# A change to a kernel

A Trainium2 kernel in Tile. Each change is traced through the code before it is run; then its result is given, and at the end why.

## The inputs

From the reference program:

~~~python
D_MODEL = 1024
BATCH = 1
SEQ = 2048
DEPTH = 1
CHUNK = 64
D_MIX = 2 * D_MODEL
SSD_WIDTH = D_MIX // 2
SSD_HEAD_DIM = 64
SSD_HEADS = SSD_WIDTH // SSD_HEAD_DIM
SSD_GROUPS = 2
SSD_STATE = 128
SSD_CONV = 4
SSD_XBC = SSD_WIDTH + 2 * SSD_GROUPS * SSD_STATE
ML_WIDTH = D_MIX - SSD_WIDTH
ML_HEADS = 8
ML_HEAD_DIM = ML_WIDTH // ML_HEADS
ML_CONV = 4
IN_COLS = (SSD_WIDTH + SSD_XBC + SSD_HEADS) + (4 * ML_WIDTH + 2 * ML_HEADS)
MOE_GROUPS = 4
EXPERTS_PER_GROUP = 8
N_EXPERTS = MOE_GROUPS * EXPERTS_PER_GROUP
TOP_K = 2
D_EXPERT = D_MODEL // 2
EPS = 1e-6
STAB_INIT = -1e30
kernel_name = "hybrid_ssd_mlstm_hiermoe_block"
_drawn_inputs = setup_inputs
def setup_inputs(seed: int = 0) -> dict:
    key = jax.random.key(seed)
    ks = jax.random.split(key, 26)
    nrm = lambda k, s, sc: jax.random.normal(k, s, jnp.float32) * sc
    dt0 = jnp.exp(jax.random.uniform(ks[6], (DEPTH, SSD_HEADS), jnp.float32, math.log(1e-3), math.log(1e-1)))
    return {
        "x": jax.random.normal(ks[0], (BATCH, SEQ, D_MODEL), jnp.float32),
        "norm1_w": 1.0 + nrm(ks[1], (DEPTH, D_MODEL), 0.02),
        "w_in": nrm(ks[2], (DEPTH, D_MODEL, IN_COLS), D_MODEL ** -0.5),
        "ssd_conv_w": nrm(ks[3], (DEPTH, SSD_CONV, SSD_XBC), SSD_CONV ** -0.5),
        "ssd_conv_b": nrm(ks[4], (DEPTH, SSD_XBC), 0.02),
        "ssd_dt_bias": dt0 + jnp.log(-jnp.expm1(-dt0)),
        "ssd_a_log": jnp.log(jax.random.uniform(ks[5], (DEPTH, SSD_HEADS), jnp.float32, 1.0, 16.0)),
        "ssd_d": 1.0 + nrm(ks[7], (DEPTH, SSD_HEADS), 0.1),
        "ssd_norm_w": 1.0 + nrm(ks[8], (DEPTH, SSD_WIDTH), 0.02),
        "ml_conv_w": nrm(ks[9], (DEPTH, ML_CONV, 2 * ML_WIDTH), ML_CONV ** -0.5),
        "ml_conv_b": nrm(ks[10], (DEPTH, 2 * ML_WIDTH), 0.02),
        "ml_i_bias": nrm(ks[11], (DEPTH, ML_HEADS), 0.1),
        "ml_f_bias": 3.0 + 3.0 * jax.random.uniform(ks[12], (DEPTH, ML_HEADS), jnp.float32),
        "ml_norm_w": 1.0 + nrm(ks[13], (DEPTH, ML_WIDTH), 0.02),
        "w_out": nrm(ks[14], (DEPTH, D_MIX, D_MODEL), D_MIX ** -0.5),
        "norm2_w": 1.0 + nrm(ks[15], (DEPTH, D_MODEL), 0.02),
        "router_g_w": nrm(ks[16], (DEPTH, D_MODEL, MOE_GROUPS), D_MODEL ** -0.5),
        "router_g_b": nrm(ks[17], (DEPTH, MOE_GROUPS), 0.01),
        "router_e_w": nrm(ks[18], (DEPTH, D_MODEL, N_EXPERTS), D_MODEL ** -0.5),
        "router_e_b": nrm(ks[19], (DEPTH, N_EXPERTS), 0.01),
        "exp_w_gate": nrm(ks[20], (DEPTH, N_EXPERTS, D_MODEL, D_EXPERT), D_MODEL ** -0.5),
        "exp_w_up": nrm(ks[21], (DEPTH, N_EXPERTS, D_MODEL, D_EXPERT), D_MODEL ** -0.5),
        "exp_w_down": nrm(ks[22], (DEPTH, N_EXPERTS, D_EXPERT, D_MODEL), D_EXPERT ** -0.5),
        "norm_f_w": 1.0 + nrm(ks[23], (D_MODEL,), 0.02),
    }
def setup_inputs(seed=0):
    import zlib
    import numpy as np
    out = dict(_drawn_inputs(seed))
    spreads = {}
    factors = {'ssd_norm_w': 10.332,
     'ml_conv_b': 4.011,
     'ml_i_bias': 64.0,
     'ml_norm_w': 16.059,
     'router_g_b': 28.155,
     'router_e_b': 19.045,
     'norm_f_w': 8.469,
     'norm2_w': 4.923}
    for name, (base, spread) in spreads.items():
        noise = np.random.default_rng([zlib.crc32(name.encode()), seed]).standard_normal(out[name].shape)
        drawn = base * np.exp(spread * noise) if base else spread * noise
        out[name] = __import__('jax').numpy.asarray(drawn.astype(out[name].dtype))
    for name, factor in factors.items():
        out[name] = (out[name] * factor).astype(out[name].dtype)
    return out
~~~

## The kernel

This version passes the check below. Parts that the changes do not touch are left out, as marked.

~~~python
# ... lines 1 to 5 stand in the diff
from concourse._compat import with_exitstack
F32 = mybir.dt.float32
F32R = mybir.dt.float32r
I32 = mybir.dt.int32
U32 = mybir.dt.uint32
AF = mybir.ActivationFunctionType
OP = mybir.AluOpType
PSUM = bass.MemoryType.PSUM
DRAM = bass.MemoryType.DRAM
D = 1024
S = 2048
T = 512
NB = S // T
L = 128
NC = T // L
KD = D // 128
SH = 16
MH = 8
NE = 32
NG = 4
FE = 512
EPS = 1e-6
# ... lines 28 to 37 stand in the diff
@with_exitstack
def hybrid_block_kernel(ctx, tc, x, norm1_w, w_in, ssd_conv_w, ssd_conv_b, ssd_dt_bias, ssd_a_log,
                        ssd_d, ssd_norm_w, ml_conv_w, ml_conv_b, ml_i_bias, ml_f_bias, ml_norm_w,
                        w_out, norm2_w, router_g_w, router_g_b, router_e_w, router_e_b,
                        exp_w_gate, exp_w_up, exp_w_down, norm_f_w, out, nblk=NB, dbg=None):
    nc = tc.nc
    V, A, G, PE = nc.vector, nc.scalar, nc.gpsimd, nc.tensor
    dbg = dbg or {}
    consts = ctx.enter_context(tc.tile_pool(name="consts", bufs=1))
    dram = ctx.enter_context(tc.tile_pool(name="dram", bufs=1, space=DRAM))
    x1d = dram.tile([S, D], F32, name="x1d")
    rx, mx = ExitStack(), ExitStack()
    rt = rx.enter_context(tc.tile_pool(name="rt", bufs=1, side="right"))
    ps_s = ctx.enter_context(tc.tile_pool(name="ps_s", bufs=2, space=PSUM))
# ... lines 52 to 58 stand in the diff
    tmp = mx.enter_context(tc.tile_pool(name="tmp", bufs=2))
    ps_acc = mx.enter_context(tc.tile_pool(name="ps_acc", bufs=4, space=PSUM))
    def sc(shape, name):
        return ps_s.tile(shape, F32, name=name, tag="sc")
    def x_load(b):
        xt = []
# ... lines 65 to 70 left out
    x0 = x_load(0)
    it = tmp.tile([128, 128], I32, name="it", tag="ta")
    G.iota(it, pattern=[[1, 128]], base=0, channel_multiplier=-1)
    ident = consts.tile([128, 128], F32, name="ident")
    V.tensor_scalar(ident, it, 0.0, None, op0=OP.is_equal)
    tri = consts.tile([128, 128], F32, name="tri")
    V.tensor_scalar(tri, it, 0.0, None, op0=OP.is_ge)
# ... lines 78 to 87 left out
    V.tensor_scalar(tris, it, 0.0, None, op0=OP.is_gt)
    eio = consts.tile([128, NE], F32, name="eio")
    G.iota(eio, pattern=[[1, NE]], base=0, channel_multiplier=0, allow_small_or_imprecise_dtypes=True)
    gio = consts.tile([128, NE], F32, name="gio")
    G.iota(gio, pattern=[[1, NG], [0, NE // NG]], base=0, channel_multiplier=0,
           allow_small_or_imprecise_dtypes=True)
    tio = consts.tile([128, S // 128], F32, name="tio")
    G.iota(tio, pattern=[[128, S // 128]], base=0, channel_multiplier=1, allow_small_or_imprecise_dtypes=True)
# ... lines 96 to 99 left out
    pcol = consts.tile([128, 172], F32, name="pcol")
# ... lines 101 to 103 left out
    wg = consts.tile([128, KD, 64], F32R, name="wg")
    selg = consts.tile([64, 32], F32, name="selg")
    V.tensor_tensor(selg, ident[0:64, 0:32], ident[0:64, 32:64], op=OP.add)
    wr = consts.tile([128, KD, 36], F32, name="wr")
# ... lines 108 to 114 stand in the diff
            G.dma_start(rows[r:r + n, j, :], src)
        prow(CW_S, ssd_conv_w.rearrange("k (t p) -> (k t) p", p=128), 48)
        prow(CW_M, ml_conv_w.rearrange("k (t p) -> (k t) p", p=128), 64)
        prow(CB_S, ssd_conv_b.rearrange("o (t p) -> (o t) p", p=128), 12)
        prow(CB_M, ml_conv_b.rearrange("o (t p) -> (o t) p", p=128), 16)
        prow(N1, norm1_w.rearrange("o (t p) -> (o t) p", p=128), 8)
        prow(NS, ssd_norm_w.rearrange("o (t p) -> (o t) p", p=128), 8)
        prow(NM, ml_norm_w.rearrange("o (t p) -> (o t) p", p=128), 8)
# ... lines 123 to 156 left out
        V.tensor_scalar(s, v.bitcast(I32), 1, None, op0=OP.arith_shift_right)
# ... lines 158 to 166 left out
    G.memset(hist, 0.0)
    st = pers.tile([128, 2, T], F32, name="st")
    G.memset(st, 0.0)
    cst = pers.tile([128, MH, 129], F32, name="cst")
# ... lines 171 to 177 stand in the diff
    br2 = pers.tile([64, T], F32R, name="br2")
    V.tensor_copy(br2, zro[0:64])
    def split(hi, lo, src, w=None):
        if w is None:
            A.copy(hi, src)
            V.tensor_tensor(lo, src, hi.bitcast(F32), op=OP.subtract)
# ... lines 184 to 194 stand in the diff
                sw = None if scale is None else pcol[:, scale + 2 * kp + k:scale + 2 * kp + k + 1]
                split(hi, lo, raw[:, k, :], sw)
# ... lines 197 to 203 stand in the diff
            two = [next(ps), next(ps)]
            for i in range(4):
                s = slice(i * 128, i * 128 + 128)
                for k, whi, wlo in two:
                    shi, slo = src(k)
                    for n, (a, b) in enumerate(((shi, whi), (slo, whi), (shi, wlo))):
                        f = k == 0 and n == 0
                        e = k == nk - 1 and n == 2
                        if kind == "c":
# ... lines 213 to 243 stand in the diff
        V.tensor_scalar(sst, sst, 1.0 / D, EPS, op0=OP.mult, op1=OP.add)
        rsqrt(gcol, rst, sst, 4)
        for i in range(4):
            if i % 2:
                V.tensor_scalar(xt[i], xt[i], rst[:, i:i + 1], None, op0=OP.mult)
            else:
                A.activation(xt[i], xt[i], AF.Copy, scale=rst[:, i:i + 1])
            for q in range(2):
                tp = sc([128, 4, 128], "tp")
# ... lines 253 to 271 stand in the diff
        V.tensor_copy(sa[:, :, 0:16], gg[:, :, 0:16])
        V.tensor_scalar(sa[:, :, 16:24], gg[:, :, 24:32], -1.0, None, op0=OP.mult)
        sy = rt.tile([128, NC, 24], F32, name="sy")
        V.scalar_tensor_tensor(sy, sa, -1.0, sa, op0=OP.mult, op1=OP.max)
        A.activation(sy, sy, AF.Exp, scale=-1.0)
        sd = rt.tile([128, NC, 24], F32, name="sd")
        V.tensor_scalar(sd, sy, 2.0, None, op0=OP.add)
        V.reciprocal(sd, sd)
        V.tensor_tensor(sy, sy, sd, op=OP.mult)
        V.tensor_tensor(sd, sy, sy, op=OP.mult)
        sq = rt.tile([128, NC, 24], F32, name="sq")
        V.tensor_scalar(sq, sd, 1.0 / 17, None, op0=OP.mult)
        for d in (15, 13, 11, 9, 7, 5, 3):
            V.scalar_tensor_tensor(sq, sq, 1.0 / d, sd, op0=OP.add, op1=OP.mult)
        V.scalar_tensor_tensor(sq, sq, 1.0, sy, op0=OP.add, op1=OP.mult)
        V.tensor_scalar(sa, sa, 0.0, None, op0=OP.max)
        dt = gcol.tile([128, NC, 24], F32, name="dt")
# ... lines 289 to 300 stand in the diff
        eacs = gcol.tile([128, NC, SH], F32, name="eacs")
        A.activation(eacs, cum[:, :, 0:16], AF.Exp)
        etot = gcol.tile([128, NC, SH], F32, name="etot")
        A.activation(etot, tot[:, :, 0:16], AF.Exp)
        dec = gcol.tile([128, NC, SH], F32, name="dec")
        V.tensor_tensor(dec, tot[:, :, 0:16], cum[:, :, 0:16], op=OP.subtract)
        A.activation(dec, dec, AF.Exp)
        vs = gcol.tile([128, NC, MH], F32, name="vs")
        V.tensor_tensor(vs, gg[:, :, 16:24], cum[:, :, 16:24], op=OP.subtract)
        def to_rows(src, n, name):
            r = sc([n, T], name)
            for c in range(NC):
                PE.transpose(r[:, c * L:c * L + L], src[:, c, :], ident)
            return r
        def split_rows(dst, at, n, src):
# ... lines 316 to 327 stand in the diff
        V.tensor_tensor(ir.rearrange("h (c l) -> h c l", l=L), ur.rearrange("h (c l) -> h c l", l=L),
                        bc(mr[:, 0:T:L, None], [8, NC, L]), op=OP.add)
# ... lines 330 to 349 stand in the diff
                PE.transpose(tp[:, k, :], x1[:, i, (4 * n + k) * 128:(4 * n + k) * 128 + 128], ident)
            xT = alloc([128, 4, 128], F32, name="xT", tag="m", bufs=3)
# ... lines 352 to 357 stand in the diff
            V.tensor_tensor(r["l0"], r["l0"], pl, op=OP.add)
    def route(b, r):
        sq = rt.tile([128, 4], F32, name="rsq")
# ... lines 361 to 363 left out
        V.tensor_tensor(sq, r["s2"][:, :, 0], r["s2"][:, :, 1], op=OP.add)
        V.tensor_scalar(sq, sq, 1.0 / D, EPS, op0=OP.mult, op1=OP.add)
# ... lines 366 to 379 left out
        V.tensor_reduce(pg, ge, axis=mybir.AxisListType.X, op=OP.add)
        V.reciprocal(pg, pg)
        em = rt.tile([128, 4, NE], F32, name="em", tag="em")
        V.tensor_tensor(em, bc(gio[:, None, :], [128, 4, NE]), bc(gi[:, :, None], [128, 4, NE]), op=OP.is_equal)
# ... lines 384 to 388 left out
        ei = rt.tile([128, 4, 2], F32, name="ei")
        V.tensor_copy(ei, ix8[:, :, 0:2])
# ... lines 391 to 397 stand in the diff
        V.tensor_tensor(gt[:, :, 0], sm, pg, op=OP.mult)
        V.tensor_tensor(gt[:, :, 1], gt[:, :, 0], ex, op=OP.mult)
        oh = rt.tile([128, 2, 4, NE], F32, name="oh")
        for n in range(2):
            V.tensor_tensor(oh[:, n], bc(eio[:, None, :], [128, 4, NE]), bc(ei[:, :, n:n + 1], [128, 4, NE]),
                            op=OP.is_equal)
        ob = rt.tile([128, 4, NE], F32, name="ob", tag="em")
# ... lines 405 to 418 left out
        sl = rt.tile([128, 4, 2], I32, name="sl")
        V.scalar_tensor_tensor(sl, ei, float(S), rk, op0=OP.mult, op1=OP.add)
        tk = tio[:, 4 * b:4 * b + 4]
        key = rt.tile([128, 4, 2], F32, name="key")
        V.tensor_scalar(key, rk, 256.0, float(NE), op0=OP.is_ge, op1=OP.mult)
        V.tensor_tensor(key, key, ei, op=OP.add)
        en = rt.tile([128, 4, 2, 8], I32, name="ent")
# ... lines 426 to 430 left out
        last = V.tensor_copy(ef[:, :, 1, 5], ef[:, :, 0, 4])
        V.tensor_copy(en[:, :, :, 0], bc(tk[:, :, None], [128, 4, 2]))
        V.tensor_copy(ef[:, :, :, 2], gt)
        V.tensor_copy(ef[:, :, :, 3], bc(r2[:, :, None], [128, 4, 2]))
        if b == nblk - 1:
            pc = sc([1, NE], "pcnt")
            PE.matmul(pc, ones[:, 0:1], ohs, start=True, stop=True)
# ... lines 438 to 444 stand in the diff
        for o in scat[1:]:
# ... lines 446 to 451 stand in the diff
                mybir.DependencyClass.Sync, mybir.DependencyReason.DATA), reason="the lists")
    scat, todo = [], []
    def moe(x1, rs):
        me = ExitStack()
        wr_ = me.enter_context(tc.tile_pool(name="m_raw", bufs=RAW, reuse_waits="tile"))
        wk = me.enter_context(tc.tile_pool(name="m_w", bufs=WK, reuse_waits="tile"))
        pa = me.enter_context(tc.tile_pool(name="m_pa", bufs=4, space=PSUM, reuse_waits="tile"))
        seq = [i % NG * (NE // NG) + i // NG for i in range(NE)]
        def piece(raw, col, sub):
            hi = wk.tile([128, T], F32R, name="hi", tag="hi")
            lo = wk.tile([128, T], F32R, name="lo", tag="lo")
            if col is not None:
                w = pcol[:, N2 + col:N2 + col + 1]
                A.activation(hi, raw, AF.Copy, scale=w)
                V.scalar_tensor_tensor(lo, raw, w, hi.bitcast(F32), op0=OP.mult, op1=OP.subtract)
            else:
                A.copy(hi, raw)
                sub.tensor_tensor(lo, raw, hi.bitcast(F32), op=OP.subtract)
            return hi, lo
# ... lines 471 to 477 stand in the diff
                two = [load(w, e, kp * 256, 0) for w in (exp_w_gate, exp_w_up)]
                for k in range(2):
                    for r in two:
                        yield piece(r[:, k, :], 2 * kp + k, V)
# ... lines 482 to 487 left out
        def stream():
            yield from up_pieces(seq[0])
            for i, e in enumerate(seq):
                if i + 1 < NE:
                    yield from up_pieces(seq[i + 1])
                yield from down_pieces(e)
        ahead, rest = [], stream()
        def feed(n):
            ahead.extend(islice(rest, max(n, 0)))
        def pull(n):
            feed(n - len(ahead))
            w = ahead[:n]
# ... lines 500 to 511 stand in the diff
        nf = mp.tile([128, D], F32, name="nf", bufs=1)
        nc.sync.dma_start(nf, norm_f_w.to_broadcast([128, D]))
        xgs = [mp.tile([128, D], F32, name="xg%d" % t, bufs=1) for t in range(2)]
# ... lines 515 to 521 stand in the diff
                                        in_offset=bass.IndirectOffsetOnAxis(ap=en[:, 0:1], axis=0),
                                        bounds_check=S - 1, oob_is_err=False)
        def pair(n, name):
            return [mp.tile([128, n, 128], F32R, name=name + p) for p in "hl"]
        def turn(dst, src):
# ... lines 527 to 532 left out
        def entry(at):
            en = mp.tile([128, 8], I32, name="en", bufs=8)
# ... lines 535 to 543 left out
        def act(t, h, en):
            rs = en.bitcast(F32)[:, 3:4]
            A.activation(h, pas[t][0], AF.Silu, scale=rs)
            V.scalar_tensor_tensor(h, pas[t][1], rs, h, op0=OP.mult, op1=OP.mult)
        def down(t, h, w, n, en):
            for f, ww in enumerate(w):
                passes(pys[n], h, f, ww, f == 0, f == 3)
            pv = pvs[t][:, n * T:n * T + T]
# ... lines 552 to 558 stand in the diff
            ef = en.bitcast(F32)
            o = mp.tile([128, D], F32, name="o")
            A.activation(o, nf, AF.Identity, scale=ef[:, 4:5], bias=ef[:, 5:6])
            V.tensor_scalar(sq, sq, 1.0 / D, EPS, op0=OP.mult, op1=OP.add)
            r = mp.tile([128, 1], F32, name="r")
            rsqrt(mp, r, sq, 1)
# ... lines 565 to 573 left out
        def puti(i, t, en, sq):
            d = put(t, en, sq)
            apart(i, d)
            puts.append((i, d))
        def more(n):
            feed(min(n, WK - len(ahead)))
        order = ExitStack()
        order.enter_context(tc.manual_schedule())
        ens, ns, xs, hs, ht = {}, {}, {}, {}, {}
# ... lines 583 to 598 stand in the diff
            if nxt:
                fetch(i + 1)
            if sq is not None:
                puti(i - 2, 0, ens[i - 2][0], sq)
            if late:
                apart(j, gather(pvs[0], out, ens[j][0]))
# ... lines 605 to 617 left out
            if cur:
# ... lines 619 to 622 left out
                hs[i] = [mp.tile([128, T], F32, name="h") for t in range(2)]
# ... lines 624 to 630 left out
            if late:
                wd = pull(4)
                down(0, ht[j][0], wd, 0, ens[j][0])
            if nxt:
                with tc.If(ns[i + 1] > 1):
                    turn(xs[i + 1][1], xgs[1])
            more(FEED[3])
# ... lines 638 to 643 stand in the diff
                    for n in range(2):
# ... lines 645 to 653 stand in the diff
            for e in range(NE):
                nt = nc.values_load(cnt[0:1, e:e + 1], min_val=0, max_val=S // 128)
                with tc.If(nt > 2):
                    wu, wd = list(up_pieces(e)), list(down_pieces(e))
                    with tc.For_i(2, nt, 1) as t:
                        en = entry(bass.ds(t * 128 + e * S, 128))
                        gather(xgs[0], x1d, en)
                        x, h, hp = pair(KD, "x"), mp.tile([128, T], F32, name="h"), pair(4, "h")
                        turn(x, xgs[0])
                        up(0, x, wu, 0)
                        act(0, h, en)
                        gather(pvs[0], out, en)
                        turn(hp, h)
                        for n in range(2):
# ... lines 668 to 681 stand in the diff
            g = j % 2
            if j < 2:
                t = tmp.tile([128, T], F32, name="bt", tag="m", bufs=3)
                bt.append(t)
            else:
                t = blk.tile([128, T], F32, name="ct%d" % g)
                ct.append(t)
            conv(acc[j], 8 + j, t)
        for g in range(2):
            p = sc([128, NC, 128], "tb")
            for c in range(NC):
                PE.transpose(p[:, c, :], bt[g][:, c * L:c * L + L], ident)
            t = blk.tile([128, NC, 128], F32, name="bn%d" % g)
            A.copy(t, p)
            bn.append(t)
            p = sc([128, NC, L], "cb")
            for c in range(NC):
                s = slice(c * L, c * L + L)
                PE.matmul(p[:, c, :], bt[g][:, s], ct[g][:, s], start=True, stop=True)
# ... lines 701 to 708 stand in the diff
                conv(acc[j], 4 * g + j, xc)
                p = sc([128, NC, 128], "tx")
                for c in range(NC):
                    PE.transpose(p[:, c, :], xc[:, c * L:c * L + L], ident)
                A.copy(xs[:, :, j * 128:j * 128 + 128], p)
            return xs
# ... lines 715 to 718 left out
        def ssd_scan(g, xs):
            hg = slice(8 * g, 8 * g + 8)
            for half in range(2):
                py = [ps_y.tile([128, T], F32, name="py", tag="py") for _ in range(2)]
# ... lines 723 to 748 left out
                for ci in range(2):
# ... lines 750 to 753 left out
                    PE.matmul(pS, bn[g][:, c, :], xe, start=True, stop=True)
                    pi = sc([128, T], "pi")
                    PE.matmul(pi, ct[g][:, c * L:c * L + L], st[:, g], start=True, stop=True)
                    V.tensor_tensor(v64(st[:, g]), v64(st[:, g]), h64(etot[:, c, hg]), op=OP.mult)
                    y = tmp.tile([128, T], F32, name="y", tag="tb")
                    V.tensor_tensor(v64(y), v64(pi), h64(eacs[:, c, hg]), op=OP.mult)
                    V.tensor_tensor(st[:, g], st[:, g], pS, op=OP.add)
# ... lines 761 to 769 stand in the diff
                    PE.transpose(p[:, c, :], src(c, j), ident)
                w = pcol[:, nw + j:nw + j + 1]
# ... lines 772 to 782 stand in the diff
        def ssd_gate(g, xs):
# ... lines 784 to 790 stand in the diff
                V.tensor_tensor(xs[:, i, :], xs[:, i, :], z, op=OP.mult)
                A.activation(t, xs[:, i, :], AF.Square, accum_out=sy2[:, i:i + 1])
            V.tensor_scalar(sy2, sy2, 1.0 / T, 4.0 * EPS, op0=OP.mult, op1=OP.add)
            ry = gcol.tile([128, 4], F32, name="ry")
# ... lines 795 to 806 stand in the diff
        def ml_v(u):
            v = ring.tile([128, NC, 4, 129], F32, name="v", tag="ring")
            G.memset(v[:, :, :, 128:129], 1.0)
            acc = product("t", w_in, 0, KD, V0 + u * T, hsrc, N1)
            for i in range(4):
                A.copy(v[:, i, :, 0:128], acc[i].rearrange("p (j d) -> p j d", d=128))
            return v
        def ml_scan(u, q, k, v):
# ... lines 815 to 826 left out
                m = tmp.tile([128, NC, L], F32, name="mm", tag="m", bufs=3)
# ... lines 828 to 867 left out
            rs = gcol.tile([128, NC, 4], F32, name="rs")
            rsqrt(gcol, rs.rearrange("p c j -> p (c j)"), va.rearrange("p c j -> p (c j)"), NC * 4)
            V.tensor_tensor(rs, rs, dn, op=OP.mult)
            for c in range(NC):
# ... lines 872 to 906 stand in the diff
        more = b + 1 < nblk
# ... lines 908 to 935 stand in the diff
        "ml_conv_w", "ml_conv_b", "ml_i_bias", "ml_f_bias", "ml_norm_w", "w_out", "norm2_w",
        "router_g_w", "router_g_b", "router_e_w", "router_e_b", "exp_w_gate", "exp_w_up", "exp_w_down",
        "norm_f_w"]
def kernel(**inputs):
    import numpy as _np
    import concourse.bacc as _bacc
    from concourse.bass_utils import run_bass_kernel_spmd as _run
    nc = _bacc.Bacc("TRN2", target_bir_lowering=False, num_devices=1)
    arrays, args = {}, []
    for name in _INS:
# ... lines 946 to 949 left out
        args.append(nc.dram_tensor(f"in_{name}_dram", a.shape, mybir.dt.from_np(a.dtype), kind="ExternalInput").ap())
    args.append(nc.dram_tensor("out_0_dram", (S, D), F32, kind="ExternalOutput").ap())
# ... lines 952 to 955 left out
~~~

## The check

Each version is built for the chip and then run in the instruction-level simulator with its race detector on. The run must end, and the outputs must be finite and agree with the reference within bounds. A version can fail by a data race, a semaphore race, a deadlock, NaN or inf, wrong values, a read of memory that it has not written, or a refusal by the build. The simulator fills memory that was never written with NaN and refuses most reads of bytes that still belong to an earlier tile. Tile gives a tile its slot at its first write; tiles of one tag take their slots in the order in which the code first writes them, while other ready work may be reordered; a deadlock over slots is found when the kernel is built. The race detector takes semaphore waits and drains, with what follows from them, as order. Queue order serves between TensorE's matmuls and transposes, except in the row-tile case below; on another engine it does not order a compute instruction's write after an earlier compute instruction's read, whatever the distance. It also counts as data races, when nothing orders them, two engines on one PSUM bank and 32-partition quadrant, reads included; two matmuls from different row tiles of one tiling mode into one bank and quadrant; and two Pool instructions in which different Q7 cores both read or both write the same 16 partitions, the cores being counted from each operand's start partition. A wait on an engine's compute instruction covers its earlier compute instructions. Most reads of SBUF or PSUM bytes last written under another tensor's name are refused, padding included.

## Change 1, to the kernel above

~~~diff
--- before.py
+++ after.py
@@ -1,5 +1,5 @@
 from contextlib import ExitStack
-from itertools import islice
+from itertools import chain, islice
 import concourse.bass as bass
 import concourse.tile as tile
 from concourse import mybir
@@ -28,10 +28,10 @@
 NEG = -1e30
 Z0, X0, B0, DT0, Q0, K0, V0, O0, I0 = 0, 1024, 2048, 2560, 2576, 3600, 4624, 5648, 6672
 KSCALE = 128 ** -0.5
-RAW, WK = 7, 28
+RAW, WK = 6, 28
 ENGS = (mybir.EngineType.PE, mybir.EngineType.Activation, mybir.EngineType.DVE, mybir.EngineType.Pool)
 FEED = 5, 2, 2, 3, 4, 8
-FIRST = 10
+FIRST, START = 10, 20
 WB = 5
 def bc(ap, shape):
     return ap.to_broadcast(shape)
@@ -52,7 +52,7 @@
     ps_y = ctx.enter_context(tc.tile_pool(name="ps_y", bufs=2, space=PSUM))
     pers = mx.enter_context(tc.tile_pool(name="pers", bufs=1))
     hp = mx.enter_context(tc.tile_pool(name="hp", bufs=2))
-    ring = mx.enter_context(tc.tile_pool(name="ring", bufs=5))
+    ring = mx.enter_context(tc.tile_pool(name="ring", bufs=6))
     blk = mx.enter_context(tc.tile_pool(name="blk", bufs=1))
     gcol = mx.enter_context(tc.tile_pool(name="gcol", bufs=2))
     wp = mx.enter_context(tc.tile_pool(name="wp", bufs=2))
@@ -108,7 +108,7 @@
     rb = consts.tile([128, 36], F32, name="rb")
     CW_S, CW_M, CB_S, CB_M, N1, NS, NM, N2 = 0, 48, 112, 124, 140, 148, 156, 164
     if True:
-        rows = tmp.tile([128, 2, 128], F32, name="rows", tag="th")
+        rows = tmp.tile([128, 2, 128], F32, name="rows", tag="th", bufs=3)
         V.memset(rows, 0.0)
         def prow(at, src, n):
             r, j = at % 124, at // 124
@@ -171,7 +171,7 @@
     G.memset(cst, 0.0)
     mlast = pers.tile([8, 1], F32, name="mlast")
     V.memset(mlast, NEG)
-    zro = tmp.tile([128, T], F32, name="zro", tag="th")
+    zro = tmp.tile([128, T], F32, name="zro", tag="th", bufs=3)
     V.memset(zro, 0.0)
     br1 = pers.tile([128, T], F32R, name="br1")
     V.tensor_copy(br1, zro)
@@ -184,11 +184,12 @@
         else:
             A.activation(hi, src, AF.Copy, scale=w)
             V.scalar_tensor_tensor(lo, src, w, hi.bitcast(F32), op0=OP.mult, op1=OP.subtract)
+    loads = []
     def wpieces(w, r0, nk, c0, scale=None):
         for kp in range(nk // 2):
             raw = wp.tile([128, 2, T], F32, name="raw", tag="raw")
             a = r0 + kp * 256
-            nc.sync.dma_start(raw, w[a:a + 256, c0:c0 + T].rearrange("(k p) c -> p k c", p=128))
+            loads.append(nc.sync.dma_start(raw, w[a:a + 256, c0:c0 + T].rearrange("(k p) c -> p k c", p=128)))
             for k in range(2):
                 hi = wp.tile([128, T], F32R, name="whi", tag="whi", bufs=WB)
                 lo = wp.tile([128, T], F32R, name="wlo", tag="wlo", bufs=WB)
@@ -197,7 +198,7 @@
                 yield 2 * kp + k, hi, lo
     def accs():
         return [ps_acc.tile([128, T], F32, name="acc", tag="acc") for _ in range(4)]
-    def product(kind, w, r0, nk, c0, src, scale=None):
+    def product(kind, w, r0, nk, c0, src, scale=None, side=iter(())):
         acc = accs()
         ps = wpieces(w, r0, nk, c0, scale)
         for k0 in range(0, nk, 2):
@@ -213,31 +214,36 @@
                             PE.matmul(acc[i], b[:, s], a, start=f, stop=e)
                         else:
                             PE.matmul(acc[i], a[:, s], b, start=f, stop=e)
+                next(side, None)
         return acc
     def conv(ps, ct, dest):
         n, cw, c, b = (12, CW_S, ct, CB_S + ct) if ct < 12 else (16, CW_M, ct - 12, CB_M + ct - 12)
         w = [pcol[:, cw + k * n + c:cw + k * n + c + 1] for k in range(4)]
-        raw = tmp.tile([128, T + 3], F32, name="craw", tag="craw")
+        raw = tmp.tile([128, T + 3], F32, name="craw", tag="craw", bufs=4)
         G.tensor_copy(raw[:, 0:3], hist[:, ct, :])
         A.copy(raw[:, 3:], ps)
         h = G.tensor_copy(hist[:, ct, :], raw[:, T:T + 3])
         if todo:
             with tc.issue_after(h.ins):
                 enlist(*todo.pop(0))
-        a = tmp.tile([128, T], F32, name="cacc", tag="cacc")
-        A.activation(a, ps, AF.Identity, bias=pcol[:, b:b + 1], scale=w[3])
+        a = dest
+        A.activation(a, raw[:, 3:], AF.Identity, bias=pcol[:, b:b + 1], scale=w[3])
         for k in range(3):
-            V.scalar_tensor_tensor(a, raw[:, k:k + T], w[k], a, op0=OP.mult, op1=OP.add)
-        t = tmp.tile([128, T], F32, name="cth", tag="th")
+            (V if k else G).scalar_tensor_tensor(a, raw[:, k:k + T], w[k], a, op0=OP.mult, op1=OP.add)
+        t = tmp.tile([128, T], F32, name="cth", tag="th", bufs=3)
         A.activation(t, a, AF.Tanh)
         V.scalar_tensor_tensor(dest, t, 1.0, a, op0=OP.add, op1=OP.mult)
-    def h_prep(xt):
+    def whole(steps):
+        for _ in steps:
+            pass
+    def h_prep(xt, hs):
         ssq = gcol.tile([128, 4, 2], F32, name="ssq")
         sst = gcol.tile([128, 4], F32, name="sst")
         rst = gcol.tile([128, 4], F32, name="rst")
-        hs = [[hp.tile([128, 4, T], F32R, name=n, tag=n) for n in ("hh", "hl")] for q in range(2)]
+        two = [[hp.tile([128, 4, T], F32R, name=n, tag=n) for n in ("hh", "hl")] for q in range(2)]
+        hs += [[t[:, k % 4, :] for t in two[k // 4]] for k in range(KD)]
         for i in range(4):
-            junk = tmp.tile([128, T], F32, name="junk", tag="th")
+            junk = tmp.tile([128, T], F32, name="junk", tag="th", bufs=3)
             for n in range(2):
                 A.activation(junk, xt[i][:, n * T:n * T + T], AF.Square, accum_out=ssq[:, i, n:n + 1])
         V.tensor_tensor(sst, ssq[:, :, 0], ssq[:, :, 1], op=OP.add)
@@ -253,19 +259,22 @@
                 for k in range(4):
                     kk = 4 * q + k
                     PE.transpose(tp[:, k, :], xt[i][:, kk * 128:kk * 128 + 128], ident)
-                hh, hl = (a[:, :, i * 128:i * 128 + 128] for a in hs[q])
+                hh, hl = (a[:, :, i * 128:i * 128 + 128] for a in two[q])
                 split(hh, hl, tp)
-        return [(hs[k // 4][0][:, k % 4, :], hs[k // 4][1][:, k % 4, :]) for k in range(KD)]
-    def gates1(hs):
+                yield
+    def gates1(hs, to):
         gp = ps_y.tile([64, T], F32, name="gp", tag="py")
         for k in range(KD):
             for n in range(2):
                 PE.matmul(gp, wg[:, k, :], hs[k][n], start=k + n == 0, stop=k + n == KD)
+            if k % 2:
+                yield
         gs = tmp.tile([64, T], F32, name="gs", tag="cacc")
         A.copy(gs, gp)
         gt = sc([128, NC, 32], "gt")
         for c in range(NC):
             PE.matmul(gt[:, c, :], gs[:, c * L:c * L + L], selg, start=True, stop=True)
+        yield
         gg = gcol.tile([128, NC, 32], F32, name="gg")
         V.tensor_tensor(gg, gt, bc(gb[:, None, :], [128, NC, 32]), op=OP.add)
         sa = rt.tile([128, NC, 24], F32, name="sa")
@@ -289,12 +298,13 @@
         V.scalar_tensor_tensor(dt, sq, 2.0, sa, op0=OP.mult, op1=OP.add)
         ad = gcol.tile([128, NC, 24], F32, name="ad")
         V.tensor_tensor(ad, dt, bc(coef[:, None, :], [128, NC, 24]), op=OP.mult)
-        return gg, dt, ad
-    def gates2(gg, dt, ad):
+        to += [gg, dt, ad]
+    def gates2(gg, dt, ad, to):
         cp = sc([128, 2, NC * 24], "cp")
         adf = ad.rearrange("p c h -> p (c h)")
         PE.matmul(cp[:, 0, :], tri, adf, start=True, stop=True)
         PE.matmul(cp[:, 1, :], ones, adf, start=True, stop=True)
+        yield
         cs = gcol.tile([128, 2, NC, 24], F32, name="cs")
         V.tensor_copy(cs.rearrange("p t c h -> p t (c h)"), cp)
         cum, tot = cs[:, 0], cs[:, 1]
@@ -316,12 +326,14 @@
             A.copy(dst[at:at + n], src)
             V.tensor_tensor(dst[at + 32:at + 32 + n], src, dst[at:at + n].bitcast(F32), op=OP.subtract)
         split_rows(br1, 0, 16, to_rows(cum[:, :, 0:16], 16, "ra"))
+        yield
         lf = tmp.tile([8, T], F32, name="lf", tag="cacc")
         A.copy(lf, to_rows(ad[:, :, 16:24], 8, "rl"))
-        mr = tmp.tile([8, T + 1], F32, name="mr", tag="craw")
+        mr = tmp.tile([8, T + 1], F32, name="mr", tag="craw", bufs=4)
         V.tensor_copy(mr[:, 0:1], mlast)
         V.tensor_tensor_scan(mr[:, 1:], lf, to_rows(gg[:, :, 16:24], 8, "ri"), mlast, op0=OP.add, op1=OP.max)
         V.tensor_copy(mlast, mr[:, T:T + 1])
+        yield
         ur = tmp.tile([8, T], F32, name="ur", tag="cacc")
         V.tensor_tensor(ur, to_rows(cum[:, :, 16:24], 8, "rf"), mr[:, 1:], op=OP.subtract)
         ir = tmp.tile([8, T], F32, name="ir", tag="cacc")
@@ -330,20 +342,21 @@
         A.activation(ir, ir, AF.Exp)
         split_rows(br1, 64, 8, ur)
         split_rows(br2, 0, 8, ir)
+        yield
         mc = sc([128, NC, MH], "mc")
         for c in range(NC):
             PE.transpose(mc[:, c, :], mr[:, 1 + c * L:1 + c * L + L], ident[0:8, 0:8])
         enm = gcol.tile([128, NC, MH], F32, name="enm")
         V.tensor_scalar(enm, mc, -1.0, 88.0, op0=OP.mult, op1=OP.min)
         A.activation(enm, enm, AF.Exp)
-        return dt, cum, eacs, etot, dec, vs, enm
+        to += [dt, cum, eacs, etot, dec, vs, enm]
     def route_half(n, x1, r, alloc):
         if n == 0:
             r["s2"] = rt.tile([128, 4, 2], F32, name="s2")
             r["l0"] = rt.tile([128, 4, 36], F32, name="l0")
         pl = ps_y.tile([128, 4, 36], F32, name="pl", tag="py")
         for i in range(4):
-            junk = alloc([128, T], F32, name="junk", tag="th")
+            junk = alloc([128, T], F32, name="junk", tag="th", bufs=3)
             A.activation(junk, x1[:, i, n * T:n * T + T], AF.Square, accum_out=r["s2"][:, i, n:n + 1])
             tp = sc([128, 4, 128], "tr")
             for k in range(4):
@@ -352,6 +365,7 @@
             A.copy(xT, tp)
             for k in range(4):
                 PE.matmul(pl[:, i, :], xT[:, k, :], wr[:, 4 * n + k, :], start=k == 0, stop=k == 3)
+            yield
         if n == 0:
             V.tensor_copy(r["l0"], pl)
         else:
@@ -391,7 +405,7 @@
         gt = rt.tile([128, 4, 2], F32, name="gates")
         ex = rt.tile([128, 4], F32, name="ex")
         V.tensor_tensor(ex, mx8[:, :, 1], mx8[:, :, 0], op=OP.subtract)
-        A.activation(ex, ex, AF.Exp)
+        lexp = A.activation(ex, ex, AF.Exp)
         sm = rt.tile([128, 4], F32, name="sm")
         V.tensor_scalar(sm, ex, 1.0, None, op0=OP.add)
         V.reciprocal(sm, sm)
@@ -438,7 +452,7 @@
             V.tensor_scalar(cnt[:, 0:NE], pc, 127.0, None, op0=OP.add)
             V.tensor_reduce(cnt[:, NE:], cnt[:, 0:NE], axis=mybir.AxisListType.X, op=OP.max)
             V.tensor_scalar(cnt, cnt, 7, None, op0=OP.arith_shift_right)
-        return last, en, sl
+        return (last, lexp), en, sl
     def enlist(en, sl, i, n):
         d = G.indirect_dma_start(out=lst, out_offset=bass.IndirectOffsetOnAxis(ap=sl[:, i, n:n + 1], axis=0),
                                  in_=en[:, i, n, :], in_offset=None)
@@ -446,6 +460,16 @@
             tc.declare_no_dep(d.ins, o.ins, reason="other entries")
         after(d, scat[:1])
         scat.append(d)
+    def stores(t0, x1):
+        for o in (x1d, out):
+            for i in range(4):
+                with tc.issue_after(loads[-1].ins):
+                    nc.sync.dma_start(o[t0 + i * 128:t0 + i * 128 + 128, :], x1[:, i, :])
+                yield
+    def routed(b, x1, rs):
+        yield from route_half(1, x1, rs, tmp.tile)
+        _, en, sl = route(b, rs)
+        todo.extend((en, sl, i, n) for i in range(4) for n in range(2))
     def after(d, ds):
         for o in ds:
             tc.add_manual_dep(d.ins, o.ins.name, mybir.DependencyInfo(
@@ -471,7 +495,7 @@
         def load(w, e, r, c):
             raw = wr_.tile([128, 2, T], F32, name="mraw", tag="mraw")
             w = w[e] if isinstance(e, int) else w[bass.ds(e, 1)].rearrange("o r c -> (o r) c")
-            nc.sync.dma_start(raw, w[r:r + 256, c:c + T].rearrange("(k p) c -> p k c", p=128))
+            loads.append(nc.sync.dma_start(raw, w[r:r + 256, c:c + T].rearrange("(k p) c -> p k c", p=128)))
             return raw
         def up_pieces(e):
             for kp in range(KD // 2):
@@ -500,12 +524,12 @@
             del ahead[:n]
             return w
         with tc.tile_pool(name="m_r", bufs=2, side="right", reuse_waits="tile") as mr:
-            route_half(1, x1, rs, mr.tile)
+            whole(route_half(1, x1, rs, mr.tile))
             last, en, sl = route(nblk - 1, rs)
             for i in range(4):
                 for n in range(2):
                     enlist(en, sl, i, n)
-        with tc.issue_after(last.ins):
+        with tc.issue_after(last[0].ins), tc.issue_after(last[1].ins):
             feed(FIRST)
         rx.close()
         mp = me.enter_context(tc.tile_pool(name="m_x", bufs=2, reuse_waits="tile"))
@@ -515,7 +539,7 @@
         pvs = [mp.tile([128, D], F32, name="pv%d" % t, bufs=1) for t in range(2)]
         pas = [[pa.tile([128, T], F32, name="%s%d" % (n, t), bufs=1) for n in ("pg", "pu")] for t in range(2)]
         pys = [ps_y.tile([128, T], F32, name="pyd%d" % t, tag="py") for t in range(2)]
-        for t in xgs + pvs:
+        for t in xgs:
             V.memset(t, 0.0)
         def gather(dst, src, en):
             return G.indirect_dma_start(out=dst, out_offset=None, in_=src,
@@ -552,7 +576,7 @@
             V.scalar_tensor_tensor(pv, pys[n], en.bitcast(F32)[:, 2:3], pv, op0=OP.mult, op1=OP.add)
         def square(t):
             sq = mp.tile([128, 1], F32, name="sq")
-            o = mp.tile([128, D], F32, name="o")
+            o = mp.tile([128, D], F32, name="junk", bufs=1)
             A.activation(o, pvs[t], AF.Square, accum_out=sq)
             return sq
         def put(t, en, sq):
@@ -583,16 +607,21 @@
         def fetch(i):
             ens[i] = [entry(slice(seq[i] * S + t * 128, seq[i] * S + t * 128 + 128)) for t in range(2)]
             ns[i] = nc.values_load(cnt[0:1, seq[i]:seq[i] + 1], engines=ENGS, min_val=0, max_val=S // 128)
-            gather(xgs[0], x1d, ens[i][0])
+            d = gather(xgs[0], x1d, ens[i][0])
             with tc.If(ns[i] > 1):
                 gather(xgs[1], x1d, ens[i][1])
             xs[i] = [pair(KD, "x") for t in range(2)]
-        fetch(0)
-        feed(20 - FIRST)
+            return d
+        feed(START - FIRST)
+        d = fetch(0)
+        for t in pvs:
+            G.memset(t, 0.0)
         turn(xs[0][0], xgs[0])
         with tc.If(ns[0] > 1):
             turn(xs[0][1], xgs[1])
+        n = len(loads)
         more(WK)
+        after(loads[n], [d])
         sq = None
         for i in range(NE + 1):
             j, cur, nxt, late = i - 1, i < NE, i + 1 < NE, i > 0
@@ -638,6 +667,8 @@
             if late:
                 wd += pull(4)
                 down(0, ht[j][0], wd[4:], 1, ens[j][0])
+                if not cur:
+                    puti(j, 0, ens[j][0], square(0))
             more(FEED[4])
             if late:
                 with tc.If(ns[j] > 1):
@@ -645,9 +676,8 @@
                         down(1, ht[j][1], wd[4 * n:4 * n + 4], n, ens[j][1])
                     puti(j, 1, ens[j][1], square(1))
             more(FEED[5])
-            if late:
+            if late and cur:
                 sq = square(0)
-        puti(NE - 1, 0, ens[NE - 1][0], sq)
         order.close()
         nmax = nc.values_load(cnt[0:1, NE:NE + 1], min_val=0, max_val=S // 128)
         with tc.If(nmax > 2):
@@ -668,14 +698,18 @@
                             down(0, hp, wd[4 * n:4 * n + 4], n, en)
                         put(0, en, square(0))
         me.close()
-    hs = h_prep(x0)
-    gate = gates2(*gates1(hs))
+    hs = []
+    whole(h_prep(x0, hs))
+    g1, gate, side, store = [], [], iter(()), iter(())
+    whole(gates1(hs, g1))
+    whole(gates2(*g1, gate))
     for b in range(nblk):
         t0 = b * T
         dt, cum, eacs, etot, dec, vs, enm = gate
         def hsrc(k, hs=hs):
             return hs[k]
-        acc = product("c", w_in, 0, KD, B0, hsrc, N1)
+        acc = product("c", w_in, 0, KD, B0, hsrc, N1, side)
+        whole(side)
         bn, ct, cbm = [], [], []
         bt = []
         for j in range(4):
@@ -701,8 +735,9 @@
             t = blk.tile([128, NC, L], F32, name="cbm%d" % g)
             V.tensor_tensor(t, p, bc(tri[:, None, :], [128, NC, L]), op=OP.mult)
             cbm.append(t)
-        def ssd_x(g):
-            acc = product("c", w_in, 0, KD, X0 + g * T, hsrc, N1)
+        def ssd_x(g, side=iter(())):
+            acc = product("c", w_in, 0, KD, X0 + g * T, hsrc, N1, side)
+            whole(side)
             xs = ring.tile([128, NC, T], F32, name="xs", tag="ring")
             for j in range(4):
                 xc = tmp.tile([128, T], F32, name="xc", tag="m", bufs=3)
@@ -761,9 +796,10 @@
                     V.tensor_tensor(y, y, py[ci], op=OP.add)
                     G.tensor_tensor(v64(xs[:, c, :]), v64(xs[:, c, :]), h64(dco[:, hg]), op=OP.mult)
                     G.tensor_tensor(xs[:, c, :], xs[:, c, :], y, op=OP.add)
-        def transposed(src, nw):
-            mh = blk.tile([128, 4, T], F32R, name="mh")
-            ml = blk.tile([128, 4, T], F32R, name="ml")
+        def transposed(src, nw, to):
+            mh = ring.tile([128, 4, T], F32R, name="mh", tag="ring")
+            ml = ring.tile([128, 4, T], F32R, name="ml", tag="ring")
+            to += [mh, ml]
             for j in range(4):
                 p = sc([128, NC, 128], "tm")
                 for c in range(NC):
@@ -772,11 +808,11 @@
                 pf = p.rearrange("p c l -> p (c l)")
                 A.activation(mh[:, j], pf, AF.Copy, scale=w)
                 V.scalar_tensor_tensor(ml[:, j], pf, w, mh[:, j].bitcast(F32), op0=OP.mult, op1=OP.subtract)
-            return mh, ml
+                yield
         x1 = rt.tile([128, 4, D], F32, name="x1")
-        def out_quarter(u, mh, ml, halves=(0, 1)):
+        def out_quarter(u, mh, ml, halves=(0, 1), side=iter(())):
             for n in halves:
-                acc = product("t", w_out, u * T, 4, n * T, lambda k: (mh[:, k], ml[:, k]))
+                acc = product("t", w_out, u * T, 4, n * T, lambda k: (mh[:, k], ml[:, k]), side=side)
                 for i in range(4):
                     xo = x1[:, i, n * T:n * T + T]
                     V.tensor_tensor(xo, xo, acc[i], op=OP.add)
@@ -784,7 +820,7 @@
             acc = product("t", w_in, 0, KD, Z0 + g * T, hsrc, N1)
             sy2 = gcol.tile([128, 4], F32, name="sy2")
             for i in range(4):
-                t = tmp.tile([128, T], F32, name="zt", tag="th")
+                t = tmp.tile([128, T], F32, name="zt", tag="th", bufs=3)
                 A.activation(t, acc[i], AF.Tanh, scale=0.5)
                 z = tmp.tile([128, T], F32, name="zz", tag="cacc")
                 V.scalar_tensor_tensor(z, t, 1.0, acc[i], op0=OP.add, op1=OP.mult)
@@ -795,12 +831,12 @@
             rsqrt(gcol, ry, sy2, 4)
             for i in range(4):
                 V.tensor_scalar(xs[:, i, :], xs[:, i, :], ry[:, i:i + 1], None, op0=OP.mult)
-        def ssd_out(g, xs):
-            mh, ml = transposed(lambda c, j: xs[:, c, j * 128:j * 128 + 128], NS + 4 * g)
-            out_quarter(g, mh, ml)
-        def ml_qk(c0, ct0, u):
+        def ssd_turn(g, xs, m):
+            return transposed(lambda c, j: xs[:, c, j * 128:j * 128 + 128], NS + 4 * g, m)
+        def ml_qk(c0, ct0, u, side=iter(())):
             dst = ring.tile([128, 4, T], F32, name="qk", tag="ring")
-            acc = product("c", w_in, 0, KD, c0 + u * T, hsrc, N1)
+            acc = product("c", w_in, 0, KD, c0 + u * T, hsrc, N1, side)
+            whole(side)
             for j in range(4):
                 conv(acc[j], ct0 + 4 * u + j, dst[:, j])
             return dst
@@ -872,35 +908,38 @@
                 for j in range(4):
                     V.tensor_scalar(v[:, c, j, 0:128], v[:, c, j, 0:128], mv[:, c, j, 0:1], rs[:, c, j:j + 1],
                                     op0=OP.subtract, op1=OP.mult)
-        def ml_gate(u, v):
-            acc = product("t", w_in, 0, KD, O0 + u * T, hsrc, N1)
+        def ml_gate(u, v, side=iter(())):
+            acc = product("t", w_in, 0, KD, O0 + u * T, hsrc, N1, side)
+            whole(side)
             for i in range(4):
-                t = tmp.tile([128, T], F32, name="ot", tag="th")
+                t = tmp.tile([128, T], F32, name="ot", tag="th", bufs=3)
                 A.activation(t, acc[i], AF.Tanh, scale=0.5)
                 V.scalar_tensor_tensor(v[:, i, :, 0:128], t.rearrange("p (j d) -> p j d", d=128), 1.0,
                                        v[:, i, :, 0:128], op0=OP.add, op1=OP.mult)
-        def ml_out(u, v):
-            return transposed(lambda c, j: v[:, c, j, 0:128], NM + 4 * u)
+        def ml_out(u, v, m):
+            return transposed(lambda c, j: v[:, c, j, 0:128], NM + 4 * u, m)
         if b == 0:
-            pad = tmp.tile([128, 32, 8], I32, name="pad", tag="th")
+            pad = tmp.tile([128, 32, 8], I32, name="pad", tag="th", bufs=3)
             G.memset(pad, 0)
             G.memset(pad[:, :, 0:1], S)
             scat.append(G.dma_start(lst.rearrange("(p a b) w -> p a (b w)", p=128, b=32),
                         bc(pad.rearrange("p b w -> p (b w)")[:, None, :], [128, NE * S // 128 // 32, 256])))
-        xs0 = ssd_x(0)
+        xs0 = ssd_x(0, store)
         ssd_scan(0, xs0)
         xs1 = ssd_x(1)
+        q1 = ml_qk(Q0, 12, 1)
         ssd_scan(1, xs1)
         ssd_gate(0, xs0)
         ssd_gate(1, xs1)
-        q0 = ml_qk(Q0, 12, 0)
+        hs, g1, gate, m0, m1, rs = [], [], [], [], [], {}
+        s0, s1 = [], []
+        q0 = ml_qk(Q0, 12, 0, ssd_turn(0, xs0, s0))
         nc.sync.dma_start(x1, x[t0:t0 + T, :].rearrange("(i p) d -> p i d", p=128))
-        ssd_out(0, xs0)
-        k0 = ml_qk(K0, 20, 0)
-        ssd_out(1, xs1)
+        out_quarter(0, *s0)
+        k0 = ml_qk(K0, 20, 0, ssd_turn(1, xs1, s1))
+        out_quarter(1, *s1)
         v0 = ml_v(0)
         ml_scan(0, q0, k0, v0)
-        q1 = ml_qk(Q0, 12, 1)
         k1 = ml_qk(K0, 20, 1)
         v1 = ml_v(1)
         ml_scan(1, q1, k1, v1)
@@ -908,28 +947,27 @@
         if more:
             xt = x_load(b + 1)
         ml_gate(0, v0)
-        ml_gate(1, v1)
-        out_quarter(2, *ml_out(0, v0))
+        ml_gate(1, v1, ml_out(0, v0, m0))
+        side = ml_out(1, v1, m1)
         if more:
-            hs = h_prep(xt)
+            side = chain(h_prep(xt, hs), side, gates1(hs, g1))
+        out_quarter(2, *m0, side=side)
+        whole(side)
+        side = iter(())
         if more:
-            g1 = gates1(hs)
-        m1 = ml_out(1, v1)
-        out_quarter(3, *m1, halves=(0,))
-        rs = {}
-        route_half(0, x1, rs, tmp.tile)
-        out_quarter(3, *m1, halves=(1,))
-        if more:
-            gate = gates2(*g1)
-            route_half(1, x1, rs, tmp.tile)
-        for i in range(4):
-            for o in (x1d, out):
-                nc.sync.dma_start(o[t0 + i * 128:t0 + i * 128 + 128, :], x1[:, i, :])
+            side = gates2(*g1, gate)
+        out_quarter(3, *m1, halves=(0,), side=side)
+        whole(side)
+        side = route_half(0, x1, rs, tmp.tile)
+        out_quarter(3, *m1, halves=(1,), side=side)
+        whole(side)
+        store = stores(t0, x1)
+        if not more:
+            whole(store)
         if "x1" in dbg:
             nc.sync.dma_start(dbg["x1"][t0:t0 + T, :].rearrange("(i p) d -> p i d", p=128), x1)
         if more:
-            _, en, sl = route(b, rs)
-            todo += [(en, sl, i, n) for i in range(4) for n in range(2)]
+            side = routed(b, x1, rs)
     mx.close()
     moe(x1, rs)
 _INS = ["x", "norm1_w", "w_in", "ssd_conv_w", "ssd_conv_b", "ssd_dt_bias", "ssd_a_log", "ssd_d", "ssd_norm_w",
~~~

### Trace

1. Inventory in diff order.
 - Imports and constants: `chain`; RAW 7→6; `START` = 20.
 - SBUF tags: ring bufs 5→6; tag th gets bufs=3; craw gets bufs=4.
 - `loads` records the weight DMAs. `product` takes a generator `side`, stepped once per accumulator `i` for each pair of k.
 - `conv` works in `dest`, reads `raw` instead of PSUM, and runs tap 0 on Pool.
 - `h_prep`, `gates1`, `gates2`, `route_half` and `transposed` become generators, all but `route_half` filling lists. mh and ml move from blk to ring.
 - `stores` and `routed` are deferred into the next block. q1 moves before `ssd_scan(1)`.
 - MoE: two issue edges; pv memsets go to Pool after `fetch(0)`; square's output gets tag junk, bufs=1; a manual dependency goes on `loads[n]`; the last put moves earlier.

2. Are generator results read before they are filled? `s0` is filled by `to += [mh, ml]` at the first step. `ml_qk` runs `whole(side)` before its convs, and `out_quarter(0, *s0)` is evaluated later. `m0` is filled inside `ml_gate(1, ...)`, which also runs `whole(side)`. `m1` and `g1` are filled by the `whole(side)` after `out_quarter(2, ...)`, ahead of `gates2(*g1, gate)` and `*m1`. `gate` is complete after the next `whole(side)`. Each unpacking follows its fill.

3. Rebinding `hs = []` mid-block: products still use `hsrc(k, hs=hs)`, whose default holds the old list. `dt, cum, ... = gate` was unpacked at block start. `h_prep(xt, hs)` and `gates1(hs, g1)` share the new list object, and `chain` runs h_prep first.

4. Tags hh and hl have two slots each, both taken by the old h. The new ones are first written in out_quarter(2)'s side, after the last old read, which is the product in `ml_gate(1, ...)`. No cycle arises.

5. Ring slots by first write, six available.
 - xs0, xs1, q1 make 3. q0's `dst` is created before its product but first written in conv, so s0's mh and ml come first (5), then q0 (6).
 - xs0 ends with ssd_turn(0), and s0 ends with out_quarter(0), which lies before the k0 product. s1's mh and ml then take two of those three slots.
 - xs1 ends after ssd_turn(1), so k0 fits. Live: q1, q0, s1 pair, k0 = 5.
 - v0 makes 6 at most. Scan 0 then frees q0 and k0; k1 and v1 bring q1, v0, k1, v1 = 4.
 - After scan 1: v0, v1, m0 pair = 4. m1's pair comes after v0's last read in ml_out(0).
 The visible tiles never need a seventh slot. The body of `x_load` is left out, so its pool cannot be counted.

6. PSUM: ps_s 2, ps_y 2 and ps_acc 4 make 8 banks, unchanged. A side step inside a product uses only sc or py. `gp` stays open over yields, but it has its own bank, and accumulators use other banks, so a start flag cannot clear its bits. The Trainium skill's PSUM page makes a first-matmul clear reach only the bank and quadrants written. `gp` starts at k+n=0 and stops at k=7, n=1, sum 8 = KD.

7. `conv`: the activation writes all of `dest`, reading `raw[:, 3:]`, which `A.copy(raw[:, 3:], ps)` wrote. Pool then reads `raw[:, 0:512]`, a `[128,1]` weight and `a`, all SBUF fp32, so Pool's ban on PSUM is not met. Partitions start at 0 throughout, so each Q7 core keeps its own rows. The final `scalar_tensor_tensor(dest, t, 1.0, a)` is exact in-place elementwise. The values are the old ones. Tag m holds bt0, bt1 and one xc in three slots; route's xT is used up before bt0's first write.

8. Can the single-slot `x1` be overwritten while deferred readers remain? `routed` ends at `whole(side)` after the B0 product, and `stores` ends at `whole(side)` in `ssd_x(0, store)`. The new x1 is first written by the sync DMA after q0. In program order all old reads come first, and Tile adds the release wait. The last block uses `whole(store)`, so x1d and out are written before moe. `loads[-1]` is always an already traced load, hence no backward edge.

9. Route half 0 reads columns 0 to 511 while out_quarter(3, halves=(1,)) later adds columns 512 to 1023. The routing reads half 1 only in `routed` or moe, once both are complete. s2 and l0 of block b are consumed at the start of b+1, long before rewriting. `todo` receives 8 entries before the B0 convs; 4 B convs and 4 X convs drain them, so `ent` and `sl` are not recycled under a pending scatter.

10. Space in mx: ring adds 8256 B, craw 2×2060 plus padding, th 2048, near 14.5 KB. Moving mh and ml out of blk returns 16384 B. In moe, RAW returns 4096 B and square's junk takes 4096 B. m_r's junk grows by 2048 B. Growth is nil or small. Left-out users of th or craw cannot be checked for matching bufs.

11. MoE feed: 10 + 10 pieces are ready at `fetch(0)`. up_pieces(seq[0]) gives 16 pieces and seq[1] gives 4. `more(WK)` asks for 8 more, so two further kp steps make four loads and `loads[n]` exists. It waits on gather `d`, which needs lists and xgs but no later weight, so no cycle is visible. Slots: 28 pieces in 28, and six raw buffers recycle through already queued splits.

12. pvs: the Pool memset is traced after `fetch(0)` and before the loop's gathers into pvs. With out-of-range entries dropped, rows left unfilled by the first gather read zero, so that initialisation still precedes the reads. xgs keeps its V memset before `d`.

13. Last expert: at i=32 `puti(30, 0, ...)` uses the old `sq`. Then `down(0, ..., 1, ...)` finishes pv0, and square and put for 31 follow at once. The t=1 put touches different tokens of the same expert. Every put still occurs once: 0 to 30 on the next trip, 31 here. `junk` in one slot is write-only, with the reuse serialised.

14. `issue_after(last[0].ins)` and `last[1]`: both belong to route, traced before feed, so the edges point backward only.

15. Weighing: no printed line fails. The riskiest new access is the deferred read of single-buffered `x1`, closed by `whole(side)` in `ssd_x(0, store)` ahead of the new load. Residual risk lies in ring pressure from left-out code and in the Pool form of `scalar_tensor_tensor`. A pass is forecast.

Verdict before the run: it passes the check (chance of passing: 77 in 100).

### Result

The version was refused by the build.

~~~text
ValueError: I-558: Engine Pool is invalid for TensorScalarPtr instruction. Must be DVE. A scalar_tensor_tensor runs only on the Vector engine (DVE), and the compiler refuses the program. Use nc.vector.scalar_tensor_tensor
  line 991, in kernel: hybrid_block_kernel(tc, *args)
  line 723, in hybrid_block_kernel: conv(acc[j], 8 + j, t)
  line 232, in conv: (V if k else G).scalar_tensor_tensor(a, raw[:, k:k + T], w[k], a, op0=OP.mult, op1=OP.add)
~~~

## Trying a fix

The build refuses line 232 in `conv`, reached from line 723, `conv(acc[j], 8 + j, t)`. Change 1 turned the tap call into `(V if k else G).scalar_tensor_tensor(...)`. For k = 0 the choice falls to `G`, which is Pool; taps 1 and 2 fall to `V`. The message calls the instruction TensorScalarPtr and allows this form on DVE alone, so memory space and partitions, which step 7 examined, cannot help; step 15 only named the Pool form as a residual risk. A repair must put tap 0 on the Vector engine. The loop line is the single place, since every conv passes through it and no other printed call asks Pool for this operation. The in-place `dest` and the read of `raw[:, 3:]` can stay.

~~~diff
--- before.py
+++ after.py
@@ -230,5 +230,5 @@
         A.activation(a, raw[:, 3:], AF.Identity, bias=pcol[:, b:b + 1], scale=w[3])
         for k in range(3):
-            (V if k else G).scalar_tensor_tensor(a, raw[:, k:k + T], w[k], a, op0=OP.mult, op1=OP.add)
+            V.scalar_tensor_tensor(a, raw[:, k:k + T], w[k], a, op0=OP.mult, op1=OP.add)
         t = tmp.tile([128, T], F32, name="cth", tag="th", bufs=3)
         A.activation(t, a, AF.Tanh)
~~~

All three taps now use the engine that the message names, as they did before the change, with the same operands and arithmetic. No tile, slot or byte is added, and the rest of change 1 stays. The build stopped at the first conv, so later faults may still be hidden: ring slots, the deferred stores and routing, or the expert stage's new order. The printed counts hold, which makes a pass likelier than a second fault. Chance of passing: 77 in 100.

The patched version passed the check.

The run confirms that with all three taps on `V` this version builds and passes the check; it was not run on a chip. The patch cures the fault and gives up only the move of tap 0 to Pool; the two `G.tensor_copy` calls of `conv` stay there. "A repair must put tap 0 on the Vector engine" is too strong: the printed `G.tensor_tensor(xs[:, c, :], xs[:, c, :], y, op=OP.add)` builds, so Pool could add a product formed elsewhere.

## Why change 1 failed

The rule that decides the case is the build's own: a `scalar_tensor_tensor` runs only on the Vector engine. Before the change the tap loop of `conv` called `V.scalar_tensor_tensor` for every `k`, so the restriction was never met. The dtype, shape and memory of the operands play no part in it.

On a chip. The build refuses this version, so no program exists and nothing reaches a chip.

The trace in hindsight. Step 7 went wrong. It said "Pool then reads `raw[:, 0:512]`, a `[128,1]` weight and `a`, all SBUF fp32, so Pool's ban on PSUM is not met". It tested memory, dtype and partitions, and assumed that Pool has the instruction at all. Step 15 named "the Pool form of `scalar_tensor_tensor`" as residual risk, yet no step tested it.

The printed code gave a warning: every other printed `scalar_tensor_tensor` is issued from `V`, while the printed `G` elementwise compute uses `tensor_tensor`, `tensor_copy`, `memset` and `iota`. That pattern is a hint, and the rule itself is the builder's.

The slot count of step 5, the 8 banks of step 6 and the feed count of step 11 (20 pieces, then 8 more from four loads) hold on recount. The trace named no definite second fault, and the patched version, which changes the tap line alone, showed none in the check.

To carry over. When a change moves an instruction to another engine, check first that the engine has that instruction; here a `scalar_tensor_tensor` is Vector only, while a plain `tensor_tensor` add builds on Pool. An engine chosen by an expression such as `(V if k else G)` needs that check for each value it can take.
